# A change to a kernel

A Trainium2 kernel in Tile. Each change is traced through the code before it is run; then its result is given, and at the end why.

## The inputs

From the reference program:

~~~python
D_MODEL = 1024
BATCH = 1
SEQ = 512
DEPTH = 1
MIX_WIDTH = D_MODEL // 2
N_BRANCH = 4
EPS = 1e-6
RWKV_HEAD_DIM = 64
RWKV_HEADS = MIX_WIDTH // RWKV_HEAD_DIM
RWKV_DECAY_LORA = 64
RWKV_A_LORA = 64
RWKV_G_LORA = 128
RWKV_DECAY_SCALE = 0.6065306597
RWKV_GN_EPS = 64e-5
GLA_HEADS = 4
GLA_DK = MIX_WIDTH // 2
GLA_DV = MIX_WIDTH
GLA_GATE_LORA = 16
GLA_TAU = 16.0
GLA_CHUNK = 16
MLSTM_HEADS = 4
MLSTM_DQK = MIX_WIDTH // 2
MLSTM_DV = MIX_WIDTH
MLSTM_CONV = 4
MLSTM_CHUNK = 64
SSD_HEADS = 8
SSD_HEAD_DIM = MIX_WIDTH // SSD_HEADS
SSD_GROUPS = 2
SSD_HPG = SSD_HEADS // SSD_GROUPS
SSD_STATE = 128
SSD_CONV = 4
SSD_CHUNK = 128
SSD_CONV_DIM = MIX_WIDTH + 2 * SSD_GROUPS * SSD_STATE
D_FF = 2816
FFN_CONV = 3
RWKV_IN = 3 * MIX_WIDTH + RWKV_DECAY_LORA + RWKV_A_LORA + RWKV_G_LORA
GLA_IN = 2 * GLA_DK + 2 * GLA_DV + GLA_GATE_LORA
MLSTM_IN = 2 * MLSTM_DQK + 2 * MLSTM_DV + 2 * MLSTM_HEADS
SSD_IN = MIX_WIDTH + SSD_CONV_DIM + SSD_HEADS
GATE_IN = N_BRANCH * D_MODEL
~~~

The reference program's inputs, by name, type and shape:

~~~text
x: float32 [1, 512, 1024]
mix_norm_g: float32 [1, 1024]
w_in: float32 [1, 1024, 10528]
rwkv_mu: float32 [1, 1792]
rwkv_w0: float32 [1, 512]
rwkv_w_up: float32 [1, 64, 512]
rwkv_a0: float32 [1, 512]
rwkv_a_up: float32 [1, 64, 512]
rwkv_g_up: float32 [1, 128, 512]
rwkv_k_k: float32 [1, 512]
rwkv_k_a: float32 [1, 512]
rwkv_r_k: float32 [1, 8, 64]
rwkv_gn_g: float32 [1, 512]
rwkv_gn_b: float32 [1, 512]
gla_f_up: float32 [1, 16, 256]
gla_f_bias: float32 [1, 256]
gla_norm_g: float32 [1, 128]
mlstm_conv_w: float32 [1, 4, 512]
mlstm_conv_b: float32 [1, 512]
mlstm_i_bias: float32 [1, 4]
mlstm_f_bias: float32 [1, 4]
mlstm_norm_g: float32 [1, 512]
ssd_conv_w: float32 [1, 4, 1024]
ssd_conv_b: float32 [1, 1024]
ssd_dt_bias: float32 [1, 8]
ssd_a_log: float32 [1, 8]
ssd_d: float32 [1, 8]
ssd_norm_g: float32 [1, 512]
branch_proj: float32 [1, 4, 512, 1024]
w_out: float32 [1, 1024, 1024]
ffn_norm_g: float32 [1, 1024]
ffn_up: float32 [1, 1024, 5632]
ffn_conv_w: float32 [1, 3, 5632]
ffn_conv_b: float32 [1, 5632]
ffn_down: float32 [1, 2816, 1024]
final_norm_g: float32 [1024]
~~~

## The kernel

This version passes the check below. Parts that the changes do not touch are left out, as marked.

~~~python
from contextlib import ExitStack
import numpy as np
import concourse.bass as bass
import concourse.tile as tile
from concourse import mybir
from concourse._compat import with_exitstack
F32 = mybir.dt.float32
F32R = mybir.dt.float32r
AF = mybir.ActivationFunctionType
ALU = mybir.AluOpType
PSUM = bass.MemoryType.PSUM
DRAM = bass.MemoryType.DRAM
P = 128
T = 512
D = 1024
KD = D // P
MIX = 512
D_FF = 2816
NF = D_FF // P
EPS = 1e-6
GN_EPS = 64e-5
DECAY = 0.6065306597
FA, FB, FC, FD, FG = 0, 1792, 3344, 4888, 6432
HD = 64
C = 64
NCH = T // C
NB = T // P
TAPS = {}
PARTS = None
NW, NWG, NWR = 15, 24, 10
def _head_cols(base, hf, j):
    heads = (4 * hf + j, 4 * hf + 2 + j)
    return np.concatenate([base + h * HD + np.arange(HD) for h in heads])
def _perm():
    return np.concatenate([_head_cols(0, hf, j) for hf in range(2) for j in range(2)])
# ... lines 36 to 39 left out
    for hf in range(2):
# ... lines 41 to 60 left out
FM = _fm_order()
FM_NAMES = list(FM)
FM_AT = {n: i for i, n in enumerate(FM_NAMES)}
TM_COLS = {"gv": FB + 512, "sz": FD, "mv": FC + 512}
TM_AT = {n: 4 * i for i, n in enumerate(TM_COLS)}
_PF = [("mu", 14), ("w0", 4), ("a0", 4), ("kk", 4), ("ka", 4), ("rk", 4), ("gng", 4), ("gnb", 4),
       ("glb", 2), ("glg", 1), ("mcw", 16), ("mcb", 4), ("mng", 4), ("scw", 32), ("scb", 8), ("sng", 4),
       ("fcw", 132), ("fcb", 44), ("smb", 1), ("sma", 1)]
PF_AT, _n = {}, 0
for _name, _k in _PF:
    PF_AT[_name] = _n
    _n += _k
NPF = _n
def _consts():
    s = np.arange(P)[:, None]
    t = np.arange(P)[None, :]
    ident = (s == t).astype(np.float32)
    causal = (s <= t).astype(np.float32)
    bd32 = causal * (s // 32 == t // 32)
    s6, t6 = np.arange(P)[:, None] % 64, np.arange(64)[None, :]
    inc, st = (s6 <= t6).astype(np.float32), (s6 < t6).astype(np.float32)
    maskz = np.concatenate([inc, st, st, inc], axis=1)
    i2 = (s6 == t6).astype(np.float32)
    ob = np.stack([(np.arange(P) < 64), (np.arange(P) >= 64)], axis=1).astype(np.float32)
    return np.ascontiguousarray(np.concatenate([ident, causal, bd32, maskz, i2, ob], axis=1, dtype=np.float32))
_CW = [("ident", 128), ("causal", 128), ("bd32", 128), ("maskz", 256), ("i2", 64), ("ob", 2)]
# ... lines 87 to 90 left out
NC_ = _n
# ... lines 92 to 96 left out
    small = np.zeros((D, P), np.float32)
# ... lines 98 to 103 left out
    wo = f["w_out"][0].reshape(4, 2, P, 2, 512).transpose(3, 0, 2, 1, 4).reshape(8, P, D)
    up = f["ffn_up"][0].reshape(KD, P, 2, NF, P).transpose(3, 2, 1, 0, 4).reshape(2 * NF, P, D)
    dn = f["ffn_down"][0].reshape(NF // 2, 2, P, 2, 512).transpose(3, 0, 2, 1, 4).reshape(NF, P, D)
    pm = _perm()
# ... lines 108 to 116 left out
    rk = f["rwkv_r_k"][0].reshape(-1)
    pf = np.concatenate([
        np.stack(mus, 1), cols(f["rwkv_w0"][0][pm]), cols(f["rwkv_a0"][0][pm]), cols(f["rwkv_k_k"][0][pm]),
        cols(f["rwkv_k_a"][0][pm]), cols(rk[pm]), cols(f["rwkv_gn_g"][0]), cols(f["rwkv_gn_b"][0]),
        cols(f["gla_f_bias"][0]), cols(f["gla_norm_g"][0]),
        np.concatenate([cols(f["mlstm_conv_w"][0][k]) for k in range(4)], 1), cols(f["mlstm_conv_b"][0]), cols(f["mlstm_norm_g"][0]),
        np.concatenate([cols(f["ssd_conv_w"][0][k]) for k in range(4)], 1), cols(f["ssd_conv_b"][0]), cols(f["ssd_norm_g"][0]),
        np.concatenate([cols(f["ffn_conv_w"][0][k]) for k in range(3)], 1), cols(f["ffn_conv_b"][0]), smb, sma], axis=1)
    wau = np.concatenate([f["rwkv_w_up"][0][:, pm], f["rwkv_a_up"][0][:, pm]], axis=0)
    gup = f["rwkv_g_up"][0]
    fup = f["gla_f_up"][0]
# ... lines 128 to 132 left out
def kernel_body(ctx: ExitStack, tc: tile.TileContext, A, out):
    nc = tc.nc
    V, S, G, PE = nc.vector, nc.scalar, nc.gpsimd, nc.tensor
    def on(p):
        return PARTS is None or p in PARTS
    def tap(name, ap):
        if name in TAPS:
            nc.sync.dma_start(TAPS[name], ap)
    cp = ctx.enter_context(tc.tile_pool(name="cp", bufs=1))
    wp = ctx.enter_context(tc.tile_pool(name="wp", bufs=1))
    psd = ctx.enter_context(tc.tile_pool(name="psd", bufs=4, space=PSUM))
    psm = ctx.enter_context(tc.tile_pool(name="psm", bufs=4, space=PSUM))
    dr = ctx.enter_context(tc.tile_pool(name="dr", bufs=1, space=DRAM))
    def pd():
        return psd.tile([P, T], F32, tag="d", name="psd")
    def pm():
        return psm.tile([P, T], F32, tag="m", name="psm")
    cst = cp.tile([P, NC_], F32, name="cst")
    pf = cp.tile([P, NPF], F32, name="pf")
    K = {n: cst[:, a:b] for n, (a, b) in C_AT.items()}
    ident = K["ident"]
    def col(name, i=0, lo=0, hi=P):
        return pf[lo:hi, PF_AT[name] + i:PF_AT[name] + i + 1]
    def split_w(src):
        raw = wp.tile([P, D], F32, tag="raw", name="raw", bufs=2)
        nc.sync.dma_start(raw, src)
        parts = []
        for h in range(2):
            hi = wp.tile([P, 512], F32R, tag="hi", name="hi", bufs=3)
            lo = wp.tile([P, 512], F32R, tag="lo", name="lo", bufs=3)
            hs = slice(512 * h, 512 * h + 512)
            with tc.high_priority(400):
                S.copy(hi, raw[:, hs])
                V.tensor_tensor(lo, raw[:, hs], hi.bitcast(F32), op=ALU.subtract)
            parts.append((hi, lo))
        return parts
    def mm3(ps, lh, ll, rh, rl, first, last):
        PE.matmul(ps, lh, rh, start=first, stop=False)
        PE.matmul(ps, lh, rl, start=False, stop=False)
        PE.matmul(ps, ll, rh, start=False, stop=last)
    x_v = A["x"].rearrange("(b p) d -> p b d", p=P)
    mhalf = cp.tile([P, 32], F32, name="mhalf")
    V.memset(mhalf, -0.5)
    one = cp.tile([P, 1], F32, name="one")
    V.memset(one, 1.0)
    def rpow(dst, src, scale, eps):
        w = src.shape[-1]
        V.tensor_scalar(dst, src, scalar1=scale, scalar2=eps, op0=ALU.mult, op1=ALU.add)
        G.tensor_tensor(dst, dst, mhalf[0:dst.shape[0], 0:w], op=ALU.pow)
    def split_fm(hi, lo, ps):
        S.copy(hi, ps)
        V.tensor_tensor(lo, ps, hi.bitcast(F32), op=ALU.subtract)
    uh = cp.tile([P, KD, T], F32R, name="uh")
    ul = cp.tile([P, KD, T], F32R, name="ul")
    def norm_T(xt, gb, b, pool, dh, dl):
        sq = pool.tile([P, D], F32, tag="sq", name="sq", bufs=1)
        ss = pool.tile([P, 1], F32, tag="ss", name="ss", bufs=2)
        S.activation(sq, xt, AF.Square, accum_out=ss)
        rpow(ss, ss, 1.0 / D, EPS)
        un = pool.tile([P, D], F32, tag="un", name="un", bufs=2)
        V.scalar_tensor_tensor(un, xt, ss, gb, op0=ALU.mult, op1=ALU.mult)
        for q in range(2):
            ps = pm()
# ... lines 196 to 200 left out
    np_ = p0.enter_context(tc.tile_pool(name="np", bufs=1))
    xt = np_.tile([P, NB, D], F32, name="xt")
    nc.sync.dma_start(xt[:, 0], x_v[:, 0])
    g1 = np_.tile([P, D], F32, name="g1")
# ... lines 205 to 214 left out
    mx = ExitStack()
    mp = mx.enter_context(tc.tile_pool(name="mp", bufs=1))
    def fm(name):
        w = split_w(A["wfm"][FM_AT[name]])
        ps = pd()
        for k in range(KD):
            hi, lo = w[k // 4]
            ks = slice((k % 4) * P, (k % 4 + 1) * P)
            mm3(ps, hi[:, ks], lo[:, ks], uh[:, k], ul[:, k], k == 0, k == KD - 1)
        return ps
    def tm(name):
        pss = [pd() for _ in range(NB)]
        for q in range(4):
            w = split_w(A["wtm"][TM_AT[name] + q])
            for kk in range(2):
                hi, lo = w[kk]
                k = 2 * q + kk
                first, last = k == 0, k == KD - 1
                for b in range(NB):
                    bs = slice(b * P, (b + 1) * P)
                    PE.matmul(pss[b], uh[:, k, bs], hi, start=first, stop=False)
                    PE.matmul(pss[b], uh[:, k, bs], lo, start=False, stop=False)
                    PE.matmul(pss[b], ul[:, k, bs], hi, start=False, stop=last)
        return pss
    wpool = [mp, NW]
    def t2(pool=None):
        pl, n = pool or wpool
        return pl.tile([P, T], F32, tag="w", name="w", bufs=n)
    def resets(n):
        m = t2()
        G.memset(m, 1.0)
        G.memset(m[:, 0:T:n], 0.0)
        return m
    wau = mp.tile([P, 512], F32, name="wau")
    nc.scalar.dma_start(wau, A["wau"])
    gup = mp.tile([P, 512], F32, name="gup")
    nc.scalar.dma_start(gup, A["gup"])
    fup = mp.tile([16, 256], F32, name="fup")
    nc.scalar.dma_start(fup, A["fup"])
    dskip = mp.tile([P, 8], F32, name="dskip")
    nc.scalar.dma_start(dskip, A["gvec"][3 * D:3 * D + 8].partition_broadcast(P))
    V.tensor_scalar(dskip, dskip, scalar1=0.5, scalar2=None, op0=ALU.mult)
    omu = mp.tile([P, 14], F32, name="omu")
    V.tensor_scalar(omu, pf[:, PF_AT["mu"]:PF_AT["mu"] + 14], scalar1=-1.0, scalar2=1.0, op0=ALU.mult, op1=ALU.add)
    hwa = mp.tile([P, 8], F32, name="hwa")
    V.tensor_scalar(hwa, pf[:, PF_AT["w0"]:PF_AT["w0"] + 8], scalar1=0.5, scalar2=None, op0=ALU.mult)
    oka = mp.tile([P, 4], F32, name="oka")
    V.tensor_scalar(oka, pf[:, PF_AT["ka"]:PF_AT["ka"] + 4], scalar1=-1.0, scalar2=1.0, op0=ALU.mult, op1=ALU.add)
    hng = mp.tile([P, 5], F32, name="hng")
    V.tensor_scalar(hng[:, 0:1], col("glg"), scalar1=0.5, scalar2=None, op0=ALU.mult)
    V.tensor_scalar(hng[:, 1:5], pf[:, PF_AT["mng"]:PF_AT["mng"] + 4], scalar1=0.5, scalar2=None, op0=ALU.mult)
    rkb = mp.tile([P, 4, HD], F32, name="rkb")
    V.tensor_copy(rkb, pf[:, PF_AT["rk"]:PF_AT["rk"] + 4].unsqueeze(2).to_broadcast([P, 4, HD]))
    merged = [None] * KD
    def out_tiles(i):
        oh = mp.tile([P, 4, T], F32R, tag="oh", name=f"oh{i}", bufs=1)
        ol = mp.tile([P, 4, T], F32R, tag="ol", name=f"ol{i}", bufs=1)
        return oh, ol
    def emit_out(name, os_):
        oh, ol = out_tiles(name)
        for j in range(4):
            S.copy(oh[:, j], os_[j])
            G.tensor_tensor(ol[:, j], os_[j], oh[:, j].bitcast(F32), op=ALU.subtract)
        tap(name + "oh", oh.bitcast(F32))
        tap(name + "ol", ol.bitcast(F32))
        return oh, ol
    def branch(i, oh, ol, kind, mh=None, ml=None):
        w = None
        for j in range(KD):
            if j % 2 == 0:
                w = split_w(A["bp"][i * 4 + j // 2])
            pg = fm(f"gt{i * 8 + j}")
            th = t2()
            S.activation(th, pg, AF.Tanh, scale=0.5)
            ps = pd()
            bh, bl = w[j % 2]
            for k in range(4):
                cs = slice(k * P, (k + 1) * P)
                mm3(ps, bh[:, cs], bl[:, cs], oh[:, k], ol[:, k], k == 0, k == 3)
            if kind == "first":
                merged[j] = mp.tile([P, T], F32, tag="mg", name=f"mg{j}", bufs=KD)
                V.scalar_tensor_tensor(merged[j], th, 1.0, ps, op0=ALU.add, op1=ALU.mult)
            else:
                V.scalar_tensor_tensor(th, th, 1.0, ps, op0=ALU.add, op1=ALU.mult)
                if kind == "mid":
                    G.tensor_tensor(merged[j], merged[j], th, op=ALU.add)
                else:
                    G.tensor_tensor(th, merged[j], th, op=ALU.add)
                    S.copy(mh[:, j], th)
                    G.tensor_tensor(ml[:, j], th, mh[:, j].bitcast(F32), op=ALU.subtract)
    def shift(ps, mi):
        y = t2()
        S.activation(y, ps, AF.Identity, scale=omu[:, mi:mi + 1])
        V.scalar_tensor_tensor(y[:, 1:T], ps[:, 0:T - 1], col("mu", mi), y[:, 1:T], op0=ALU.mult, op1=ALU.add)
        return y
    def rwkv_lo():
        wa = mp.tile([P, T], F32, name="wa")
        ps = fm("wa")
        S.activation(wa, ps, AF.Identity, scale=omu[:, 0:1])
        V.scalar_tensor_tensor(wa[:, 1:T], ps[:, 0:T - 1], col("mu", 0), wa[:, 1:T], op0=ALU.mult, op1=ALU.add)
        S.activation(wa[0:64], wa[0:64], AF.Tanh)
        sg = mp.tile([P, T], F32, name="sg")
        ps = fm("gl")
        S.activation(sg, ps, AF.Identity, scale=omu[:, 1:2])
        V.scalar_tensor_tensor(sg[:, 1:T], ps[:, 0:T - 1], col("mu", 1), sg[:, 1:T], op0=ALU.mult, op1=ALU.add)
        S.activation(sg, sg, AF.Tanh, scale=0.5)
        V.tensor_scalar(sg, sg, scalar1=0.5, scalar2=0.5, op0=ALU.mult, op1=ALU.add)
        return wa, sg
    def rwkv_proj(hf):
        m0 = 2 + 6 * hf
        jt = lambda j: 2 * hf + j
        ks = [shift(fm(f"k{hf}{j}"), m0 + j) for j in range(2)]
        psn = pm()
        for j in range(2):
            sq = t2()
            S.activation(sq, ks[j], AF.Square, scale=col("kk", jt(j)))
            for b in range(NB):
                PE.matmul(psn[:, j * 8 + b:j * 8 + b + 5:4], sq[:, b * P:(b + 1) * P], K["ob"], start=True, stop=True)
        nn = mp.tile([P, 16], F32, tag="nn", name="nn", bufs=1)
        V.tensor_scalar(nn, psn[:, 0:16], scalar1=1e-24, scalar2=None, op0=ALU.max)
        G.tensor_tensor(nn, nn, mhalf[:, 0:16], op=ALU.pow)
        pst = pm()
        PE.transpose(pst[0:16, 0:P], nn, ident)
        nt = mp.tile([16, P], F32, tag="nt", name="nt", bufs=2)
        V.tensor_copy(nt, pst[0:16, 0:P])
        nd = dr.tile([2, 2, T], F32, name=f"nd{hf}")
        nc.sync.dma_start(nd.rearrange("j h (b t) -> (j h b) t", b=NB), nt)
        nb = [t2(), t2()]
        for j in range(2):
            for h2 in range(2):
                nc.sync.dma_start(nb[j][64 * h2:64 * h2 + 64], nd[j, h2, :].partition_broadcast(64))
        rs = [shift(fm(f"r{hf}{j}"), m0 + 2 + j) for j in range(2)]
        vs = []
        for j in range(2):
            ps = fm(f"v{hf}{j}")
            y = t2()
            S.activation(y, ps, AF.Identity, scale=omu[:, m0 + 4 + j:m0 + 5 + j])
            V.scalar_tensor_tensor(y[:, 1:T], ps[:, 0:T - 1], col("mu", m0 + 4 + j), y[:, 1:T], op0=ALU.mult, op1=ALU.add)
            vs.append(y)
        return ks, rs, vs, nb
    def rwkv_half(hf, wa, sg, os_, ks, rs, vs, nb):
        m0 = 2 + 6 * hf
        jt = lambda j: 2 * hf + j
        UV = [None] * NCH
        for pr in range(NCH // 2):
# ... lines 360 to 362 left out
            for par in range(2):
                c = 2 * pr + par
                UV[c] = rp.tile([P, 4, HD], F32, tag="uv", name=f"uv{hf}{c}", bufs=8)
                rr = slice(64 * par, 64 * par + 64)
                S.copy(UV[c][rr].rearrange("p a b -> p (a b)"), psv[rr, 0:256])
        bks, krs, rks = [], [], []
        Dk = rp.tile([P, 2, NCH], F32, tag="Dk", name="Dk", bufs=2)
        rs64 = resets(C)
        for j in range(2):
            jj = jt(j)
            js = slice(jj * P, (jj + 1) * P)
            psw = pm()
            PE.matmul(psw, wau[0:64, js], wa[0:64, :], start=True, stop=True)
            lw = t2()
            S.activation(lw, psw, AF.Tanh, scale=0.5, bias=hwa[:, jj:jj + 1])
            V.tensor_scalar(lw, lw, scalar1=-0.5 * DECAY, scalar2=-0.5 * DECAY, op0=ALU.mult, op1=ALU.add)
            cc = lw
            V.tensor_tensor_scan(cc, data0=rs64, data1=lw, initial=0.0, op0=ALU.mult, op1=ALU.add)
            E3 = t2()
# ... lines 382 to 384 left out
            S.activation(E2, cc, AF.Exp, scale=-1.0)
            psa = pm()
            PE.matmul(psa, wau[64:128, js], wa[64:128, :], start=True, stop=True)
            at = t2()
# ... lines 389 to 396 left out
            bk = rp.tile([P, NCH, P], F32, tag="b4", name="bk", bufs=3)
# ... lines 398 to 401 left out
            kr = rp.tile([P, NCH, 3, C], F32, tag="kr", name="kr", bufs=2)
# ... lines 403 to 415 left out
        for h2 in range(2):
            psb = pm()
            for j in range(2):
                PE.matmul(psb[64 * j:64 * j + 64, :], rkb[64 * h2:64 * h2 + 64, jt(j), :], rks[j][64 * h2:64 * h2 + 64, :], start=True, stop=True)
# ... lines 420 to 422 left out
        lr = dr.tile([64, 32, 64], F32, name=f"lr{hf}")
        zms, GA = [], [None] * NCH
        for pr in range(NCH // 2):
            zm = rp.tile([P, 2, 2, 384], F32, tag="zm", name=f"zm{hf}{pr}", bufs=4)
# ... lines 427 to 444 left out
            for par in range(2):
                c = 2 * pr + par
                a = 64 if par == 0 else 0
                cs = 4 * (par * 4 + pr)
                nc.sync.dma_start(lr[:, cs:cs + 4, :].rearrange("s (j x) t -> s j (x t)", j=2), zm[a:a + 64, par, :, 128:256])
                vr = slice(64 - a, 128 - a)
                psa = pm()
                GA[c] = rp.tile([P, 2, 2, HD], F32, tag="ga", name=f"ga{hf}{c}", bufs=8)
                for h2 in range(2):
                    orow = slice(64 - 64 * h2, 128 - 64 * h2)
                    for j in range(2):
                        o = 128 + 64 * h2
                        PE.matmul(psa[orow, j * HD:(j + 1) * HD], zm[vr, par, j, o:o + 64], UV[c][vr, 2 * h2 + j], start=True, stop=True)
                    S.copy(GA[c][orow, h2].rearrange("p a b -> p (a b)"), psa[orow, 0:128])
                    if c == 0:
                        G.memset(GA[c][64 * h2:64 * h2 + 64, h2], 0.0)
            zms.append(zm)
        Ls = rp.tile([P, 32, 32], F32, tag="b4", name="Ls", bufs=3)
        for i in range(2):
            nc.sync.dma_start(Ls[32 * i:32 * i + 32], lr[32 * i:32 * i + 32, :, 32 * i:32 * i + 32].rearrange("s u t -> u s t"))
        M = rp.tile([P, 32, 32], F32, tag="b4", name="Mi", bufs=3)
        Ls, M = Ls[0:64], M[0:64]
        Mf = M.rearrange("p a b -> p (a b)")
        tmpf = rp.tile([64, 256], F32, tag="Mt", name="Mt", bufs=1)
# ... lines 469 to 477 left out
        mnd = dr.tile([64, 32, 32], F32, name=f"mnd{hf}")
        mtd = dr.tile([64, 32, 32], F32, name=f"mtd{hf}")
        nc.sync.dma_start(mnd, M)
        nc.sync.dma_start(mtd, Ls)
        MT = rp.tile([P, 16, 64], F32, tag="MT", name="MT", bufs=1)
        MN = t2().rearrange("p (u t) -> p u t", u=16)
        G.memset(MT, 0.0)
        for par in range(2):
# ... lines 486 to 495 left out
        for par in range(2):
# ... lines 497 to 507 left out
        Yt = rp.tile([P, NCH, 2, HD], F32, tag="b4", name="Yt", bufs=3)
        for c in range(NCH):
            pr, par = c // 2, c % 2
            a = 64 if par == 0 else 0
            ur = slice(a, a + 64)
            zm, uv, ga = zms[pr], UV[c], GA[c]
            psx = pm()
            x4 = psx.rearrange("p (u t) -> p u t", t=HD)
            for h2 in range(2):
                for j in range(2):
                    PE.matmul(x4[ur, 2 * h2 + j], krs[j][:, c, 2 - 2 * h2], ga[:, h2, j], start=True, stop=True)
            xs = rp.tile([P, 256], F32, tag="xs", name="xs", bufs=2)
            V.tensor_scalar(xs[ur], psx[ur, 0:256], scalar1=-1.0, scalar2=None, op0=ALU.mult)
            for h2 in range(2):
                for j in range(2):
                    PE.matmul(x4[ur, 4 + 2 * h2 + j], MT[ur, pr * 4 + j * 2 + h2, :], xs[ur, (2 * h2 + j) * HD:(2 * h2 + j + 1) * HD], start=True, stop=True)
            V.tensor_copy(uv[ur].rearrange("p a b -> p (a b)"), psx[ur, 256:512])
            for h2 in range(2):
# ... lines 526 to 528 left out
                for j in range(2):
                    js = slice(j * HD, (j + 1) * HD)
                    lz = zm[:, par, j, 0:128] if h2 == 0 else zm[:, par, j, 256:384]
                    if c:
                        ri = krs[j][rr, c, 0:2] if h2 == 0 else krs[j][rr, c, 1:3]
                        PE.matmul(psy[:, js], ri.rearrange("p a b -> p (a b)"), ga[rr, h2, j], start=True, stop=False)
                    PE.matmul(psy[:, js], lz, uv[:, 2 * h2 + j], start=(c == 0), stop=True)
                if c < NCH - 1:
                    V.tensor_tensor(GA[c + 1][rr, h2], psy[rr, 0:128].rearrange("p (j v) -> p j v", j=2),
                                    Dk[rr, :, c:c + 1].to_broadcast([64, 2, HD]), op=ALU.mult)
                S.copy(Yt[yr, c].rearrange("p a b -> p (a b)"), psy[yr, 0:128])
        tap(f"Yt{hf}", Yt)
        m1 = rp.tile([P, 16], F32, tag="gm", name="gm", bufs=1)
        Yv = Yt.rearrange("p c j v -> p (c j) v")
        V.tensor_reduce(m1, Yv, axis=mybir.AxisListType.X, op=ALU.add)
        V.tensor_scalar(m1, m1, scalar1=1.0 / HD, scalar2=None, op0=ALU.mult)
        V.tensor_tensor(Yv, Yv, m1.unsqueeze(2).to_broadcast([P, 16, HD]), op=ALU.subtract)
        sq = rp.tile([P, 16, HD], F32, tag="b4", name="gsq", bufs=3)
        S.activation(sq, Yv, AF.Square)
        v1 = rp.tile([P, 16], F32, tag="gv", name="gv", bufs=1)
        V.tensor_reduce(v1, sq, axis=mybir.AxisListType.X, op=ALU.add)
        rpow(v1, v1, 1.0 / HD, GN_EPS)
        V.tensor_tensor(Yv, Yv, v1.unsqueeze(2).to_broadcast([P, 16, HD]), op=ALU.mult)
        o2 = [t2(), t2()]
        for q in range(2):
# ... lines 554 to 560 left out
        for h2 in range(2):
            jn = 2 * hf + h2
            psg = pm()
            PE.matmul(psg, gup[:, jn * P:(jn + 1) * P], sg, start=True, stop=True)
            G.tensor_tensor(o2[h2], o2[h2], bvs[h2], op=ALU.add)
            V.tensor_tensor(o2[h2], o2[h2], psg, op=ALU.mult)
            os_[jn] = o2[h2]
    smt = mp.tile([P, T], F32, name="smt")
    lsg = mp.tile([P, T], F32, name="lsg")
    def small():
        w = split_w(A["wsm"][0])
        ps = pd()
        for k in range(KD):
            hi, lo = w[k // 4]
            ks = slice((k % 4) * P, (k % 4 + 1) * P)
            mm3(ps, hi[:, ks], lo[:, ks], uh[:, k], ul[:, k], k == 0, k == KD - 1)
        S.activation(smt, ps, AF.Identity, bias=col("smb"))
        ab = t2()
        S.activation(ab, ps, AF.Abs, bias=col("smb"))
        S.activation(ab, ab, AF.Exp, scale=-1.0)
        S.activation(lsg, ab, AF.Ln, bias=one)
    def gla():
        qs, ks, E = [], [], []
        for p in range(2):
            ps = pm()
            PE.matmul(ps, fup[:, p * P:(p + 1) * P], smt[0:16, :], start=True, stop=True)
# ... lines 587 to 600 left out
        for p in range(2):
# ... lines 602 to 614 left out
            dk = mp.tile([P, 16], F32, tag="gdk", name="gdk", bufs=2)
# ... lines 616 to 628 left out
            U = [t2() for _ in range(4)]
# ... lines 630 to 642 left out
            for h2 in range(2):
# ... lines 644 to 662 left out
                o = t2()
# ... lines 664 to 671 left out
        rn = mp.tile([P, 16], F32, tag="grn", name="grn", bufs=1)
# ... lines 673 to 682 left out
    def row_bcast(rn, n, name):
        pst = pm()
        PE.transpose(pst[0:4 * n, 0:P], rn, ident)
        nt = mp.tile([4 * n, P], F32, tag="nt", name="nt", bufs=2)
        V.tensor_copy(nt, pst[0:4 * n, 0:P])
        nd = dr.tile([n, T], F32, name=name)
# ... lines 689 to 695 left out
    def conv4(ps, w, b, n, i):
        y = t2()
        S.activation(y, ps, AF.Identity, scale=col(w, 3 * n + i), bias=col(b, i))
        for k in range(3):
            d = 3 - k
            V.scalar_tensor_tensor(y[:, d:T], ps[:, 0:T - d], col(w, k * n + i), y[:, d:T], op0=ALU.mult, op1=ALU.add)
        th = t2()
        S.activation(th, y, AF.Tanh, scale=0.5)
        V.scalar_tensor_tensor(y, th, 1.0, y, op0=ALU.add, op1=ALU.mult)
        return y
    def mlstm():
        q = [conv4(fm(f"mq{i}"), "mcw", "mcb", 4, i) for i in range(4)]
        fr = slice(64, 68)
        lf, B, g, M = t2(), t2(), t2(), t2()
        V.scalar_tensor_tensor(lf[fr], smt[fr], 0.0, lsg[fr], op0=ALU.min, op1=ALU.subtract)
        ones = t2()
        G.memset(ones, 1.0)
        V.tensor_tensor_scan(B[fr], data0=ones[fr], data1=lf[fr], initial=0.0, op0=ALU.mult, op1=ALU.add)
        S.copy(g[fr], smt[32:36])
        V.tensor_tensor(g[fr], g[fr], B[fr], op=ALU.subtract)
        V.tensor_tensor_scan(M[fr], data0=g[fr], data1=g[fr], initial=0.0, op0=ALU.max, op1=ALU.max)
        V.tensor_tensor(lf[fr], B[fr], M[fr], op=ALU.add)
        V.tensor_scalar(lf[fr], lf[fr], scalar1=-80.0, scalar2=None, op0=ALU.max)
        S.activation(lf[fr], lf[fr], AF.Exp, scale=-1.0)
        md = dr.tile([4, T], F32, name="md")
        nc.sync.dma_start(md, M[fr])
        Mb = []
        for h in range(4):
            mb = t2((ro, NWR))
# ... lines 725 to 730 left out
        gt = mp.tile([P, NB, 8], F32, tag="mgt", name="mgt", bufs=1)
# ... lines 732 to 734 left out
        for b in range(NB):
            v = mp.tile([P, 4, P + 1], F32, tag="w", name="mv", bufs=NW)
# ... lines 737 to 740 left out
        for h in range(4):
# ... lines 742 to 754 left out
            st = mp.tile([P, NB, 2], F32, tag="mst", name="mst", bufs=2)
# ... lines 756 to 778 left out
    def ssd(sp):
        sr = slice(96, 104)
        X = [conv4(fm(f"sx{i}"), "scw", "scb", 8, i) for i in range(8)]
        Bs, Cs = X[4:6], X[6:8]
        dt, ah = t2(), t2()
        V.scalar_tensor_tensor(dt[sr], smt[sr], 0.0, lsg[sr], op0=ALU.max, op1=ALU.add)
        ea = mp.tile([P, 1], F32, name="ea")
        S.activation(ea, col("sma"), AF.Exp)
        V.tensor_scalar(ah[sr], dt[sr], scalar1=ea[sr], scalar2=-1.0, op0=ALU.mult, op1=ALU.mult)
        rs = resets(P)
        V.tensor_tensor_scan(rs[sr], data0=rs[sr], data1=ah[sr], initial=0.0, op0=ALU.mult, op1=ALU.add)
        ah = rs
        ad = dr.tile([8, T], F32, name="ad")
# ... lines 792 to 797 left out
        tk = mp.tile([P, NB, 2, 8], F32, tag="stk", name="stk", bufs=1)
# ... lines 799 to 808 left out
        for b in range(NB):
            bs = slice(b * P, (b + 1) * P)
            ahb = sp.tile([P, 8, P], F32, tag="sab", name="sab", bufs=2)
            nc.sync.dma_start(ahb, ad[:, bs].partition_broadcast(P))
            dtk, atk = tk[:, b, 0], tk[:, b, 1]
            f = mp.tile([P, 5, 8], F32, tag="sf", name="sf", bufs=2)
# ... lines 815 to 838 left out
            Bt = sp.tile([P, 2, P], F32, tag="sbt", name="sbt", bufs=2)
# ... lines 840 to 882 left out
    small()
    outs = {}
    gp_ctx = ExitStack()
    gp = gp_ctx.enter_context(tc.tile_pool(name="gp", bufs=1))
    wpool[:] = [gp, NWG]
    if on("g"):
        outs["g"] = emit_out("g", gla())
    if on("s"):
        o_s = ssd(gp)
    if on("out"):
        branch(1, *outs["g"], "first")
    if on("s"):
        outs["s"] = emit_out("s", o_s)
    wpool[:] = [mp, NW]
    gp_ctx.close()
    rp_ctx = ExitStack()
    rp = rp_ctx.enter_context(tc.tile_pool(name="rp", bufs=1, reuse_waits="tile"))
    if on("r"):
        o_r = [None] * 4
        wa, sg = rwkv_lo()
        pj = rwkv_proj(0)
        rwkv_half(0, wa, sg, o_r, *pj)
        pj = rwkv_proj(1)
    if on("out"):
        branch(3, *outs["s"], "mid")
    if on("r"):
        rwkv_half(1, wa, sg, o_r, *pj)
        outs["r"] = emit_out("r", o_r)
    rp_ctx.close()
    mo_ctx = ExitStack()
    mo = mo_ctx.enter_context(tc.tile_pool(name="mo", bufs=1, side="right", reuse_waits="tile"))
    mh = mo.tile([P, KD, T], F32R, name="mh")
    ml = mo.tile([P, KD, T], F32R, name="ml")
    ro_ctx = ExitStack()
    ro = ro_ctx.enter_context(tc.tile_pool(name="ro", bufs=1, side="right", reuse_waits="tile"))
    if on("m"):
        o_m = mlstm()
    if on("out"):
        branch(0, *outs["r"], "mid")
    if on("m"):
        outs["m"] = emit_out("m", o_m)
    if not on("out"):
        return
    branch(2, *outs["m"], "last", mh, ml)
    ro_ctx.close()
    mx.close()
    hx = ExitStack()
    hp = ctx.enter_context(tc.tile_pool(name="hp", bufs=1, reuse_waits="tile"))
    h2 = hp.tile([P, NB, D], F32, name="h2")
    gb2 = hp.tile([P, D], F32, name="gb2")
    nc.sync.dma_start(gb2, A["gvec"][D:2 * D].partition_broadcast(P))
    gb3 = hp.tile([P, D], F32, name="gb3")
    nc.sync.dma_start(gb3, A["gvec"][2 * D:3 * D].partition_broadcast(P))
    op = hx.enter_context(tc.tile_pool(name="op", bufs=1, reuse_waits="tile"))
    woh = op.tile([P, 16, 512], F32R, name="woh")
    wol = op.tile([P, 16, 512], F32R, name="wol")
    for i in range(8):
        raw = wp.tile([P, D], F32, tag="raw", name="raw", bufs=2)
        nc.sync.dma_start(raw, A["wo"][i])
        r2 = raw.rearrange("p (k c) -> p k c", c=512)
        S.copy(woh[:, 2 * i:2 * i + 2], r2)
        V.tensor_tensor(wol[:, 2 * i:2 * i + 2], r2, woh[:, 2 * i:2 * i + 2].bitcast(F32), op=ALU.subtract)
    for b in range(NB):
        bs = slice(b * P, (b + 1) * P)
        xr = op.tile([P, D], F32, tag="xr", name="xr", bufs=2)
# ... lines 948 to 961 left out
    fp = ctx.enter_context(tc.tile_pool(name="fp", bufs=1, reuse_waits="tile"))
    ah = fp.tile([P, NF, T], F32R, name="ah")
    al = fp.tile([P, NF, T], F32R, name="al")
    def conv3(i, j):
        w = split_w(A["up"][2 * i + j])
        ps = pd()
# ... lines 968 to 972 left out
        y = fp.tile([P, T], F32, tag="y", name="y", bufs=6)
        S.activation(y, ps, AF.Identity, scale=col("fcw", 2 * 44 + n), bias=col("fcb", n))
# ... lines 975 to 982 left out
        G.tensor_tensor(yv, yg, yv, op=ALU.mult)
# ... lines 984 to 1000 left out
    for b in range(NB):
        sq = fp.tile([P, D], F32, tag="sq", name="sq", bufs=2)
        ss = fp.tile([P, 1], F32, tag="ss", name="ss", bufs=4)
# ... lines 1004 to 1007 left out
def kernel(**inputs):
# ... lines 1009 to 1013 left out
    for name, a in packed.items():
        arrays[f"in_{name}_dram"] = a
        aps[name] = nc.dram_tensor(f"in_{name}_dram", a.shape, mybir.dt.from_np(a.dtype), kind="ExternalInput").ap()
    out = nc.dram_tensor("out_0_dram", (1, T, D), F32, kind="ExternalOutput").ap()
# ... lines 1018 to 1022 left out
~~~

## The check

Each version is built for the chip and then run in the instruction-level simulator with its race detector on. The run must end, and the outputs must be finite and agree with the reference within bounds. A version can fail by a data race, a semaphore race, a deadlock, NaN or inf, wrong values, a read of memory that it has not written, or a refusal by the build. The simulator fills memory that was never written with NaN and refuses most reads of bytes that still belong to an earlier tile. Tile gives a tile its slot at its first write; tiles of one tag take their slots in the order in which the code first writes them, while other ready work may be reordered; a deadlock over slots is found when the kernel is built.

## Change 1, to the kernel above

~~~diff
--- before.py
+++ after.py
@@ -26,8 +26,9 @@
 NCH = T // C
 NB = T // P
 TAPS = {}
+NRAW = 3
 PARTS = None
-NW, NWG, NWR = 15, 24, 10
+NW, NWG, NWS, NWM, NTH = 13, 15, 22, 21, 2
 def _head_cols(base, hf, j):
     heads = (4 * hf + j, 4 * hf + 2 + j)
     return np.concatenate([base + h * HD + np.arange(HD) for h in heads])
@@ -154,16 +155,16 @@
     def col(name, i=0, lo=0, hi=P):
         return pf[lo:hi, PF_AT[name] + i:PF_AT[name] + i + 1]
     def split_w(src):
-        raw = wp.tile([P, D], F32, tag="raw", name="raw", bufs=2)
-        nc.sync.dma_start(raw, src)
         parts = []
         for h in range(2):
+            hs = slice(512 * h, 512 * h + 512)
+            raw = wp.tile([P, 512], F32, tag="raw", name="raw", bufs=NRAW)
+            nc.sync.dma_start(raw, src[:, hs])
             hi = wp.tile([P, 512], F32R, tag="hi", name="hi", bufs=3)
             lo = wp.tile([P, 512], F32R, tag="lo", name="lo", bufs=3)
-            hs = slice(512 * h, 512 * h + 512)
             with tc.high_priority(400):
-                S.copy(hi, raw[:, hs])
-                V.tensor_tensor(lo, raw[:, hs], hi.bitcast(F32), op=ALU.subtract)
+                S.copy(hi, raw)
+                V.tensor_tensor(lo, raw, hi.bitcast(F32), op=ALU.subtract)
             parts.append((hi, lo))
         return parts
     def mm3(ps, lh, ll, rh, rl, first, last):
@@ -189,7 +190,7 @@
         ss = pool.tile([P, 1], F32, tag="ss", name="ss", bufs=2)
         S.activation(sq, xt, AF.Square, accum_out=ss)
         rpow(ss, ss, 1.0 / D, EPS)
-        un = pool.tile([P, D], F32, tag="un", name="un", bufs=2)
+        un = pool.tile([P, D], F32, tag="un", name="un", bufs=1)
         V.scalar_tensor_tensor(un, xt, ss, gb, op0=ALU.mult, op1=ALU.mult)
         for q in range(2):
             ps = pm()
@@ -212,8 +213,7 @@
     p0.close()
     tap("uh", uh.bitcast(F32))
     tap("ul", ul.bitcast(F32))
-    mx = ExitStack()
-    mp = mx.enter_context(tc.tile_pool(name="mp", bufs=1))
+    mp = ctx.enter_context(tc.tile_pool(name="mp", bufs=1))
     def fm(name):
         w = split_w(A["wfm"][FM_AT[name]])
         ps = pd()
@@ -245,12 +245,6 @@
         G.memset(m, 1.0)
         G.memset(m[:, 0:T:n], 0.0)
         return m
-    wau = mp.tile([P, 512], F32, name="wau")
-    nc.scalar.dma_start(wau, A["wau"])
-    gup = mp.tile([P, 512], F32, name="gup")
-    nc.scalar.dma_start(gup, A["gup"])
-    fup = mp.tile([16, 256], F32, name="fup")
-    nc.scalar.dma_start(fup, A["fup"])
     dskip = mp.tile([P, 8], F32, name="dskip")
     nc.scalar.dma_start(dskip, A["gvec"][3 * D:3 * D + 8].partition_broadcast(P))
     V.tensor_scalar(dskip, dskip, scalar1=0.5, scalar2=None, op0=ALU.mult)
@@ -263,12 +257,12 @@
     hng = mp.tile([P, 5], F32, name="hng")
     V.tensor_scalar(hng[:, 0:1], col("glg"), scalar1=0.5, scalar2=None, op0=ALU.mult)
     V.tensor_scalar(hng[:, 1:5], pf[:, PF_AT["mng"]:PF_AT["mng"] + 4], scalar1=0.5, scalar2=None, op0=ALU.mult)
-    rkb = mp.tile([P, 4, HD], F32, name="rkb")
-    V.tensor_copy(rkb, pf[:, PF_AT["rk"]:PF_AT["rk"] + 4].unsqueeze(2).to_broadcast([P, 4, HD]))
     merged = [None] * KD
+    def ob():
+        return mp.tile([P, T], F32, tag="ob", name="ob", bufs=4)
     def out_tiles(i):
-        oh = mp.tile([P, 4, T], F32R, tag="oh", name=f"oh{i}", bufs=1)
-        ol = mp.tile([P, 4, T], F32R, tag="ol", name=f"ol{i}", bufs=1)
+        oh = br.tile([P, 4, T], F32R, tag="oh", name=f"oh{i}", bufs=1)
+        ol = br.tile([P, 4, T], F32R, tag="ol", name=f"ol{i}", bufs=1)
         return oh, ol
     def emit_out(name, os_):
         oh, ol = out_tiles(name)
@@ -284,7 +278,7 @@
             if j % 2 == 0:
                 w = split_w(A["bp"][i * 4 + j // 2])
             pg = fm(f"gt{i * 8 + j}")
-            th = t2()
+            th = br.tile([P, T], F32, tag="th", name="th", bufs=NTH)
             S.activation(th, pg, AF.Tanh, scale=0.5)
             ps = pd()
             bh, bl = w[j % 2]
@@ -292,7 +286,7 @@
                 cs = slice(k * P, (k + 1) * P)
                 mm3(ps, bh[:, cs], bl[:, cs], oh[:, k], ol[:, k], k == 0, k == 3)
             if kind == "first":
-                merged[j] = mp.tile([P, T], F32, tag="mg", name=f"mg{j}", bufs=KD)
+                merged[j] = br.tile([P, T], F32, tag="mg", name=f"mg{j}", bufs=KD)
                 V.scalar_tensor_tensor(merged[j], th, 1.0, ps, op0=ALU.add, op1=ALU.mult)
             else:
                 V.scalar_tensor_tensor(th, th, 1.0, ps, op0=ALU.add, op1=ALU.mult)
@@ -307,13 +301,23 @@
         S.activation(y, ps, AF.Identity, scale=omu[:, mi:mi + 1])
         V.scalar_tensor_tensor(y[:, 1:T], ps[:, 0:T - 1], col("mu", mi), y[:, 1:T], op0=ALU.mult, op1=ALU.add)
         return y
+    rs64, W = [None], {}
     def rwkv_lo():
-        wa = mp.tile([P, T], F32, name="wa")
+        rs64[0] = rp.tile([P, T], F32, name="rs64")
+        G.memset(rs64[0], 1.0)
+        G.memset(rs64[0][:, 0:T:C], 0.0)
+        W["wau"] = rp.tile([P, 512], F32, name="wau")
+        nc.scalar.dma_start(W["wau"], A["wau"])
+        W["gup"] = rp.tile([P, 512], F32, name="gup")
+        nc.scalar.dma_start(W["gup"], A["gup"])
+        W["rkb"] = rp.tile([P, 4, HD], F32, name="rkb")
+        V.tensor_copy(W["rkb"], pf[:, PF_AT["rk"]:PF_AT["rk"] + 4].unsqueeze(2).to_broadcast([P, 4, HD]))
+        wa = rp.tile([P, T], F32, name="wa")
         ps = fm("wa")
         S.activation(wa, ps, AF.Identity, scale=omu[:, 0:1])
         V.scalar_tensor_tensor(wa[:, 1:T], ps[:, 0:T - 1], col("mu", 0), wa[:, 1:T], op0=ALU.mult, op1=ALU.add)
         S.activation(wa[0:64], wa[0:64], AF.Tanh)
-        sg = mp.tile([P, T], F32, name="sg")
+        sg = rp.tile([P, T], F32, name="sg")
         ps = fm("gl")
         S.activation(sg, ps, AF.Identity, scale=omu[:, 1:2])
         V.scalar_tensor_tensor(sg[:, 1:T], ps[:, 0:T - 1], col("mu", 1), sg[:, 1:T], op0=ALU.mult, op1=ALU.add)
@@ -352,6 +356,7 @@
             V.scalar_tensor_tensor(y[:, 1:T], ps[:, 0:T - 1], col("mu", m0 + 4 + j), y[:, 1:T], op0=ALU.mult, op1=ALU.add)
             vs.append(y)
         return ks, rs, vs, nb
+    last_pe = [None]
     def rwkv_half(hf, wa, sg, os_, ks, rs, vs, nb):
         m0 = 2 + 6 * hf
         jt = lambda j: 2 * hf + j
@@ -367,24 +372,25 @@
                 S.copy(UV[c][rr].rearrange("p a b -> p (a b)"), psv[rr, 0:256])
         bks, krs, rks = [], [], []
         Dk = rp.tile([P, 2, NCH], F32, tag="Dk", name="Dk", bufs=2)
-        rs64 = resets(C)
         for j in range(2):
             jj = jt(j)
             js = slice(jj * P, (jj + 1) * P)
             psw = pm()
-            PE.matmul(psw, wau[0:64, js], wa[0:64, :], start=True, stop=True)
+            with tc.issue_after(last_pe[0]) if last_pe[0] is not None else ExitStack():
+                PE.matmul(psw, W["wau"][0:64, js], wa[0:64, :], start=True, stop=True)
             lw = t2()
             S.activation(lw, psw, AF.Tanh, scale=0.5, bias=hwa[:, jj:jj + 1])
             V.tensor_scalar(lw, lw, scalar1=-0.5 * DECAY, scalar2=-0.5 * DECAY, op0=ALU.mult, op1=ALU.add)
             cc = lw
-            V.tensor_tensor_scan(cc, data0=rs64, data1=lw, initial=0.0, op0=ALU.mult, op1=ALU.add)
+            V.tensor_tensor_scan(cc, data0=rs64[0], data1=lw, initial=0.0, op0=ALU.mult, op1=ALU.add)
             E3 = t2()
             S.activation(E3, cc, AF.Exp)
             V.tensor_copy(Dk[:, j], E3[:, C - 1:T:C])
             E2 = cc
             S.activation(E2, cc, AF.Exp, scale=-1.0)
             psa = pm()
-            PE.matmul(psa, wau[64:128, js], wa[64:128, :], start=True, stop=True)
+            with tc.issue_after(last_pe[0]) if last_pe[0] is not None else ExitStack():
+                PE.matmul(psa, W["wau"][64:128, js], wa[64:128, :], start=True, stop=True)
             at = t2()
             S.activation(at, psa, AF.Tanh, scale=0.5, bias=hwa[:, 4 + jj:5 + jj])
             V.tensor_scalar(at, at, scalar1=0.5, scalar2=0.5, op0=ALU.mult, op1=ALU.add)
@@ -416,7 +422,7 @@
         for h2 in range(2):
             psb = pm()
             for j in range(2):
-                PE.matmul(psb[64 * j:64 * j + 64, :], rkb[64 * h2:64 * h2 + 64, jt(j), :], rks[j][64 * h2:64 * h2 + 64, :], start=True, stop=True)
+                PE.matmul(psb[64 * j:64 * j + 64, :], W["rkb"][64 * h2:64 * h2 + 64, jt(j), :], rks[j][64 * h2:64 * h2 + 64, :], start=True, stop=True)
             bv = t2()
             V.tensor_tensor(bv, psb, vs[h2], op=ALU.mult)
             bvs.append(bv)
@@ -447,17 +453,6 @@
                 a = 64 if par == 0 else 0
                 cs = 4 * (par * 4 + pr)
                 nc.sync.dma_start(lr[:, cs:cs + 4, :].rearrange("s (j x) t -> s j (x t)", j=2), zm[a:a + 64, par, :, 128:256])
-                vr = slice(64 - a, 128 - a)
-                psa = pm()
-                GA[c] = rp.tile([P, 2, 2, HD], F32, tag="ga", name=f"ga{hf}{c}", bufs=8)
-                for h2 in range(2):
-                    orow = slice(64 - 64 * h2, 128 - 64 * h2)
-                    for j in range(2):
-                        o = 128 + 64 * h2
-                        PE.matmul(psa[orow, j * HD:(j + 1) * HD], zm[vr, par, j, o:o + 64], UV[c][vr, 2 * h2 + j], start=True, stop=True)
-                    S.copy(GA[c][orow, h2].rearrange("p a b -> p (a b)"), psa[orow, 0:128])
-                    if c == 0:
-                        G.memset(GA[c][64 * h2:64 * h2 + 64, h2], 0.0)
             zms.append(zm)
         Ls = rp.tile([P, 32, 32], F32, tag="b4", name="Ls", bufs=3)
         for i in range(2):
@@ -506,17 +501,34 @@
                 PE.matmul(p2[a:a + 32, u], Y2[a + 32:a + 64, u], MT[a + 32:a + 64, u, 32:64], start=True, stop=True)
             S.activation(MT[a:a + 32, :, 32:64], p2[a:a + 32], AF.Copy, scale=-1.0)
         Yt = rp.tile([P, NCH, 2, HD], F32, tag="b4", name="Yt", bufs=3)
+        def make_ga(c):
+            pr, par = c // 2, c % 2
+            a = 64 if par == 0 else 0
+            vr = slice(64 - a, 128 - a)
+            psa = pm()
+            GA[c] = rp.tile([P, 2, 2, HD], F32, tag="ga", name=f"ga{hf}{c}", bufs=2)
+            for h2 in range(2):
+                orow = slice(64 - 64 * h2, 128 - 64 * h2)
+                for j in range(2):
+                    o = 128 + 64 * h2
+                    PE.matmul(psa[orow, j * HD:(j + 1) * HD], zms[pr][vr, par, j, o:o + 64], UV[c][vr, 2 * h2 + j], start=True, stop=True)
+                S.copy(GA[c][orow, h2].rearrange("p a b -> p (a b)"), psa[orow, 0:128])
+                if c == 0:
+                    G.memset(GA[c][64 * h2:64 * h2 + 64, h2], 0.0)
+        make_ga(0)
         for c in range(NCH):
             pr, par = c // 2, c % 2
             a = 64 if par == 0 else 0
             ur = slice(a, a + 64)
+            if c < NCH - 1:
+                make_ga(c + 1)
             zm, uv, ga = zms[pr], UV[c], GA[c]
             psx = pm()
             x4 = psx.rearrange("p (u t) -> p u t", t=HD)
             for h2 in range(2):
                 for j in range(2):
                     PE.matmul(x4[ur, 2 * h2 + j], krs[j][:, c, 2 - 2 * h2], ga[:, h2, j], start=True, stop=True)
-            xs = rp.tile([P, 256], F32, tag="xs", name="xs", bufs=2)
+            xs = rp.tile([P, 256], F32, tag="xs", name="xs", bufs=1)
             V.tensor_scalar(xs[ur], psx[ur, 0:256], scalar1=-1.0, scalar2=None, op0=ALU.mult)
             for h2 in range(2):
                 for j in range(2):
@@ -532,7 +544,7 @@
                     if c:
                         ri = krs[j][rr, c, 0:2] if h2 == 0 else krs[j][rr, c, 1:3]
                         PE.matmul(psy[:, js], ri.rearrange("p a b -> p (a b)"), ga[rr, h2, j], start=True, stop=False)
-                    PE.matmul(psy[:, js], lz, uv[:, 2 * h2 + j], start=(c == 0), stop=True)
+                    last_pe[0] = PE.matmul(psy[:, js], lz, uv[:, 2 * h2 + j], start=(c == 0), stop=True).ins
                 if c < NCH - 1:
                     V.tensor_tensor(GA[c + 1][rr, h2], psy[rr, 0:128].rearrange("p (j v) -> p j v", j=2),
                                     Dk[rr, :, c:c + 1].to_broadcast([64, 2, HD]), op=ALU.mult)
@@ -549,7 +561,7 @@
         V.tensor_reduce(v1, sq, axis=mybir.AxisListType.X, op=ALU.add)
         rpow(v1, v1, 1.0 / HD, GN_EPS)
         V.tensor_tensor(Yv, Yv, v1.unsqueeze(2).to_broadcast([P, 16, HD]), op=ALU.mult)
-        o2 = [t2(), t2()]
+        o2 = [ob(), ob()]
         for q in range(2):
             ps = pm()
             for c in range(4):
@@ -561,10 +573,12 @@
         for h2 in range(2):
             jn = 2 * hf + h2
             psg = pm()
-            PE.matmul(psg, gup[:, jn * P:(jn + 1) * P], sg, start=True, stop=True)
+            PE.matmul(psg, W["gup"][:, jn * P:(jn + 1) * P], sg, start=True, stop=True)
             G.tensor_tensor(o2[h2], o2[h2], bvs[h2], op=ALU.add)
             V.tensor_tensor(o2[h2], o2[h2], psg, op=ALU.mult)
             os_[jn] = o2[h2]
+    fup = mp.tile([16, 256], F32, name="fup")
+    nc.scalar.dma_start(fup, A["fup"])
     smt = mp.tile([P, T], F32, name="smt")
     lsg = mp.tile([P, T], F32, name="lsg")
     def small():
@@ -660,7 +674,7 @@
                         b0, c0 = (n - 1) // 4, (n - 1) % 4
                         cs = slice(32 * n, 32 * n + 32)
                         PE.matmul(pso[:, cs], U[c0][rr, b0 * P:(b0 + 1) * P], qb[rr, cs], start=False, stop=(ci == 3))
-                o = t2()
+                o = ob()
                 S.copy(o, pso)
                 os_.append(o)
         psq = pm()
@@ -693,8 +707,8 @@
             nc.sync.dma_start(r, nd[h].partition_broadcast(P))
             res.append(r)
         return res
-    def conv4(ps, w, b, n, i):
-        y = t2()
+    def conv4(ps, w, b, n, i, pool=None):
+        y = t2(pool)
         S.activation(y, ps, AF.Identity, scale=col(w, 3 * n + i), bias=col(b, i))
         for k in range(3):
             d = 3 - k
@@ -721,7 +735,7 @@
         nc.sync.dma_start(md, M[fr])
         Mb = []
         for h in range(4):
-            mb = t2((ro, NWR))
+            mb = t2()
             nc.sync.dma_start(mb, md[h].partition_broadcast(P))
             Mb.append(mb)
         pst = pm()
@@ -733,7 +747,7 @@
         pv = tm("mv")
         vt = []
         for b in range(NB):
-            v = mp.tile([P, 4, P + 1], F32, tag="w", name="mv", bufs=NW)
+            v = pM.tile([P, 4, P + 1], F32, tag="w", name="mv", bufs=NWM)
             S.copy(v[:, :, 0:P], pv[b].rearrange("p (h v) -> p h v", h=4))
             G.memset(v[:, :, P:P + 1], 1.0)
             vt.append(v)
@@ -880,68 +894,78 @@
             S.activation(o, ps, AF.Copy, scale=col("sng", i))
             os_.append(o)
         return os_
-    small()
     outs = {}
-    gp_ctx = ExitStack()
-    gp = gp_ctx.enter_context(tc.tile_pool(name="gp", bufs=1))
-    wpool[:] = [gp, NWG]
-    if on("g"):
-        outs["g"] = emit_out("g", gla())
-    if on("s"):
-        o_s = ssd(gp)
-    if on("out"):
-        branch(1, *outs["g"], "first")
-    if on("s"):
-        outs["s"] = emit_out("s", o_s)
-    wpool[:] = [mp, NW]
-    gp_ctx.close()
-    rp_ctx = ExitStack()
-    rp = rp_ctx.enter_context(tc.tile_pool(name="rp", bufs=1, reuse_waits="tile"))
+    def region(name, n, **kw):
+        c = ExitStack()
+        p = c.enter_context(tc.tile_pool(name=name, bufs=1, reuse_waits="tile", **kw))
+        wpool[:] = [p, n]
+        return c
+    rp_ctx = region("rp", NW)
+    rp = wpool[0]
+    o_r = [None] * 4
     if on("r"):
-        o_r = [None] * 4
         wa, sg = rwkv_lo()
         pj = rwkv_proj(0)
         rwkv_half(0, wa, sg, o_r, *pj)
+    cA = region("gA", NWG, side="right")
+    small()
+    if on("g"):
+        o_g = gla()
+    cA.close()
+    br_ctx = region("br", 0, side="right")
+    br = wpool[0]
+    if on("g"):
+        outs["g"] = emit_out("g", o_g)
+    wpool[:] = [rp, NW]
+    if on("r"):
         pj = rwkv_proj(1)
+        rwkv_half(1, wa, sg, o_r, *pj)
     if on("out"):
-        branch(3, *outs["s"], "mid")
+        branch(1, *outs["g"], "first")
     if on("r"):
-        rwkv_half(1, wa, sg, o_r, *pj)
         outs["r"] = emit_out("r", o_r)
     rp_ctx.close()
-    mo_ctx = ExitStack()
-    mo = mo_ctx.enter_context(tc.tile_pool(name="mo", bufs=1, side="right", reuse_waits="tile"))
-    mh = mo.tile([P, KD, T], F32R, name="mh")
-    ml = mo.tile([P, KD, T], F32R, name="ml")
-    ro_ctx = ExitStack()
-    ro = ro_ctx.enter_context(tc.tile_pool(name="ro", bufs=1, side="right", reuse_waits="tile"))
+    cS = region("pS", NWS)
+    pS = wpool[0]
+    if on("s"):
+        o_s = ssd(pS)
+    if on("out"):
+        branch(0, *outs["r"], "mid")
+    if on("s"):
+        outs["s"] = emit_out("s", o_s)
+    cS.close()
+    cM = region("pM", NWM, side="right")
+    pM = wpool[0]
     if on("m"):
         o_m = mlstm()
     if on("out"):
-        branch(0, *outs["r"], "mid")
+        branch(3, *outs["s"], "mid")
     if on("m"):
         outs["m"] = emit_out("m", o_m)
+    cM.close()
     if not on("out"):
         return
+    mo_ctx = ExitStack()
+    mo = mo_ctx.enter_context(tc.tile_pool(name="mo", bufs=1, reuse_waits="tile"))
+    mh = mo.tile([P, KD, T], F32R, name="mh")
+    ml = mo.tile([P, KD, T], F32R, name="ml")
     branch(2, *outs["m"], "last", mh, ml)
-    ro_ctx.close()
-    mx.close()
+    br_ctx.close()
     hx = ExitStack()
-    hp = ctx.enter_context(tc.tile_pool(name="hp", bufs=1, reuse_waits="tile"))
+    hp = ctx.enter_context(tc.tile_pool(name="hp", bufs=1, side="right", reuse_waits="tile"))
     h2 = hp.tile([P, NB, D], F32, name="h2")
     gb2 = hp.tile([P, D], F32, name="gb2")
     nc.sync.dma_start(gb2, A["gvec"][D:2 * D].partition_broadcast(P))
     gb3 = hp.tile([P, D], F32, name="gb3")
     nc.sync.dma_start(gb3, A["gvec"][2 * D:3 * D].partition_broadcast(P))
-    op = hx.enter_context(tc.tile_pool(name="op", bufs=1, reuse_waits="tile"))
+    op = hx.enter_context(tc.tile_pool(name="op", bufs=1, side="right", reuse_waits="tile"))
     woh = op.tile([P, 16, 512], F32R, name="woh")
     wol = op.tile([P, 16, 512], F32R, name="wol")
-    for i in range(8):
-        raw = wp.tile([P, D], F32, tag="raw", name="raw", bufs=2)
-        nc.sync.dma_start(raw, A["wo"][i])
-        r2 = raw.rearrange("p (k c) -> p k c", c=512)
-        S.copy(woh[:, 2 * i:2 * i + 2], r2)
-        V.tensor_tensor(wol[:, 2 * i:2 * i + 2], r2, woh[:, 2 * i:2 * i + 2].bitcast(F32), op=ALU.subtract)
+    for i in range(16):
+        raw = wp.tile([P, 512], F32, tag="raw", name="raw", bufs=NRAW)
+        nc.sync.dma_start(raw, A["wo"][i // 2][:, (i % 2) * 512:(i % 2 + 1) * 512])
+        S.copy(woh[:, i], raw)
+        V.tensor_tensor(wol[:, i], raw, woh[:, i].bitcast(F32), op=ALU.subtract)
     for b in range(NB):
         bs = slice(b * P, (b + 1) * P)
         xr = op.tile([P, D], F32, tag="xr", name="xr", bufs=2)
~~~

### Trace

1. Hunks, in diff order.
   - Constants: `NRAW = 3`; `NW, NWG, NWS, NWM, NTH = 13, 15, 22, 21, 2`; `NWR` goes.
   - `split_w`: `raw` becomes [P, 512], 3 slots, one load per half.
   - `norm_T`: `un` goes from 2 slots to 1.
   - `mp` is entered on `ctx`; `mx` goes.
   - `wau`, `gup`, `rkb`, `wa`, `sg` and a new `rs64` move to `rp`; `fup` is declared later in `mp`.
   - `ob()`: new tag "ob" in `mp`, `bufs=4`, 2048 B each.
   - `oh`, `ol`, `mg` and the new tag "th" live in `br`.
   - `rwkv_half`: `issue_after(last_pe[0])` on two matmuls; `GA` is built by `make_ga`, 2 slots instead of 8; `xs` has 1 slot; `o2 = [ob(), ob()]`.
   - `gla`: `o = ob()`. `conv4` gains `pool`; `mb` uses the current pool; `mv` goes to `pM`.
   - Driver: regions rp, gA, br, pS, pM; `rwkv_half(0)` now precedes `gla()`. Tail: `wo` is loaded in 16 halves; `hp` and `op` move to the right side.

2. `split_w`. Each half has its own `raw`, loaded from `src[:, hs]` before `S.copy(hi, raw)` and the subtract. In `branch`, `w` holds two `hi` slots while `fm` takes a third. Its second half takes that slot once k = 0..3 have been read, so three slots still progress. The `wo` loop covers i = 0..15, and `woh[:, i]` is column half i % 2 of row block i // 2, the same mapping as `2 * i:2 * i + 2`. Closed.

3. `make_ga` with two "ga" slots. Before the loop c = 0 is made. In trip 0, c = 1 is made and fills slot two. In trip 1, c = 2 needs the slot of c = 0, whose last readers are trip 0's psx and psy matmuls, already emitted. Trip 7 makes none. Each `S.copy` of a half and the `V.tensor_tensor(GA[c + 1][rr, h2], ...)` write opposite partition halves, and both precede in code the matmuls that read that `ga`, so those dependencies are tracked. `UV[c][vr]` is the half opposite to `uv[ur]`. For c = 0 the memset follows the copies. Closed. `xs` with one slot only waits on the previous trip's matmuls.

4. `issue_after`. For hf = 0, `last_pe[0]` is None and an empty `ExitStack()` stands in. For hf = 1 it is the final psy matmul of half 0, earlier in the code on the same engine. The edge points backwards and closes no cycle by itself.

5. Names. `rp` and `br` are assigned before `rwkv_lo` and `out_tiles` use them. `pM` is set before `mlstm`, and `W` is filled in `rwkv_lo` before either half. `fup` is loaded before `gla`. After `br_ctx = region("br", 0, ...)` the pool is reset by `wpool[:] = [rp, NW]`, before the next printed `t2()`.

6. Space while rp and br are both open, in bytes, from printed tiles.
   - cp: 2824 + 1164 + 128 + 4 + 32768 = 36888.
   - wp: 9 × 2048 = 18432.
   - mp: ob 8192, smt and lsg 4096, fup 1024, nt 1024, small ones about 1184: about 15520.
   - rp: w 26624, constants and `wa`/`sg` 11264, uv 8192, b4 12288, kr 12288, zm 24576, MT 4096, ga 2048, Mt and xs 2048, Dk and sums 256: 103680.
   - br: 16384 + 16384 + 4096 = 36864.

   The total is about 211384, against about 212992 (the Trainium skill's SBUF page gives roughly 208 KiB usable). The printed tiles fit by about 1.6 KB; hidden tiles and padding leave this an open small risk, not a finding.

7. The "ob" tag. Who takes its four slots, in code order? `rwkv_half(0, ...)` runs first and writes two, `o2[0]` and `o2[1]`. They are stored by `os_[jn] = o2[h2]` into `o_r[0]` and `o_r[1]`. Their last readers are `S.copy(oh[:, j], os_[j])` and the G subtract in `emit_out("r", o_r)`, after `rwkv_half(1, ...)`. Two slots are thus held for that whole span.

8. `gla()` comes next. Its loop over p in range(2) and h2 in range(2) executes `o = ob()`, `S.copy(o, pso)`, `os_.append(o)` four times. First and second trips: slots three and four. Third trip: a slot is needed while r0, r1, g0 and g1 hold all four.

9. Could g0 be released before g2 is written? After the loop there is one `psq = pm()` and one `rn` of [P, 16], which is four heads by four blocks. `row_bcast(rn, n, name)` then feeds the normalisation. The body between is left out. The printed shape gives one statistic tile covering all four heads, and `emit_out("g", o_g)` copies four entries of the returned list after `cA.close()`. Tiles of the closed `gA` would not suit that, and the move to `ob()` in `mp` serves exactly that life. So g0 and g1 stay live until after g2 and g3 have entered `rn`, and on to `emit_out("g")`.

10. Could r0 be released instead? Its release needs `emit_out("r")`, which writes an `oh` of tag "oh" with `bufs=1` in `br`. That slot is held by `ohg` until `branch(1, *outs["g"], "first")` has read it, and `ohg` in turn needs all four GLA outputs. Also, `rwkv_half(1)` takes two more "ob" tiles, which come after g2 and g3 in first-write order. So g2 waits for r0, r0 waits for `emit_out("r")`, and that waits for g2. Reordering ready work does not help, because first writes of one tag keep code order.

11. Does the old order explain four slots? With `gla` first and `emit_out("g")` before any half, four would do. The new order needs 2 + 4 = 6 live at once. After g is emitted, r needs only four, so the shortfall sits at the third GLA head. In the passing code these came from `t2()`, in `gp` with 24 slots and in `mp` with 15, so no such cycle existed.

12. Remaining places. `br` opens on the right after `gA` closes; `pM` opens on the right above `br` and closes before it; `hp` opens on the right after `br` closes. The order is stack-like. `merged` and "th" live in `br` until after `branch(2)`. The slot needs of ssd and mlstm lie partly in left-out lines and are not judged.

13. Weighing. The slot cycle on "ob" holds on every schedule, since it follows from counts and code order. The space margin is only possible trouble, and the printed sum fits. The forecast is a deadlock over slots, found when the kernel is built: the third `ob()` of `gla` can never get its slot.

Verdict before the run: it deadlocks (chance of passing: 4 in 100).

### Result

The version deadlocked.

~~~text
DeadlockException: Deadlock detected!
Tile ob_1821 (needed by I-1822, InstTensorCopy from kernel.py::678) is waiting for a slot of tag 'ob' (without tag= or offset=, a tile's tag is its name) of pool 'mp' (bufs=4); all of that tag's slots are held by ob_1180, ob_1181, ob_1608, ob_1637.
Tile psd_2088 (needed by I-2089, InstMatmult from kernel.py::171) is waiting for a slot of tag 'd' of pool 'psd' (bufs=4); all of that tag's slots are held by psd_1906, psd_1948, psd_1990, psd_2032.
Tile hi_2124 (needed by I-2126, InstTensorCopy from kernel.py::166) is waiting for a slot of tag 'hi' (without tag= or offset=, a tile's tag is its name) of pool 'wp' (bufs=3); all of that tag's slots are held by hi_2078, hi_2084, hi_2118.
Tile raw_2224 (needed by I-2225, InstDMACopy from kernel.py::162) is waiting for a slot of tag 'raw' (without tag= or offset=, a tile's tag is its name) of pool 'wp' (bufs=3); all of that tag's slots are held by raw_2122, raw_2184, raw_2190.
If the tiles on a line above must be live at the same time, raise bufs= for their tag or give some of them another tag.
  line 1042, in kernel: with tile.TileContext(nc) as tc:
~~~

## Trying a fix

Steps 7 to 10 found this: ob_1180 and ob_1181 are half 0's `o2`, ob_1608 and ob_1637 GLA's first two outputs, and ob_1821 the third. A repair can house GLA's four elsewhere until `emit_out("g")`; `rp` stays open, whereas `bufs=6` adds 4096 B to step 6's total.

~~~diff
--- before.py
+++ after.py
@@ -675,5 +675,5 @@
                         cs = slice(32 * n, 32 * n + 32)
                         PE.matmul(pso[:, cs], U[c0][rr, b0 * P:(b0 + 1) * P], qb[rr, cs], start=False, stop=(ci == 3))
-                o = ob()
+                o = t2((rp, NW))
                 S.copy(o, pso)
                 os_.append(o)
~~~

Half 0's "w" tiles die with that half, so GLA's four get slots among the 13 of `rp` and leave at `emit_out("g")`, before `rwkv_proj(1)` asks. "ob" then serves only the four RWKV outputs. No byte is added. The old 15 slots held half 0's `o2` and a reset tile during half 1, so 13 should do. Left-out tiles, the tail's space and the untried regions remain the main risk. Chance of passing: 70 in 100.

The patched version passed the check.

The run confirms that GLA's four outputs fit among the 13 "w" slots of `rp`, and that space, slots and values hold; the patched version was not run on a chip. The patch cures the fault and keeps the regions. Until `emit_out("g", o_g)`, those outputs share the 13 "w" slots of `rp` with the tiles of half 0 and `rwkv_proj(1)`. That half 0's "w" tiles die with it rested partly on left-out lines. Housing GLA's four elsewhere is one repair, not the only one: housing the RWKV outputs elsewhere would also bring the count on "ob" down to four.

## Why change 1 failed

The rule is a count: tiles of one tag that must be live together may not outnumber its `bufs`. That slots go out in first-write order comes from the check's text; that a tile holds its slot to its last reader is not stated there, but the message's four holders fit it. Before the change these tiles came from `t2()`, with 24 slots in `gp` for GLA and 15 in `mp` for RWKV, so neither branch's outputs could block the other's.

On a chip. The build stops while the instructions are being ordered, so no program exists and nothing reaches a chip.

The trace in hindsight. The forecast was right. One detail of step 3 is false, without effect on the verdict: the psy matmuls read `ga` only under `if c:`, so in trip 0 only the psx matmuls read it. Steps 7 to 11 decided it.

Step 9 rested partly on left-out lines of `gla`, where g0 and g1 must stay live; the message supports it, since both were still held. The space risk that step 6 left open is now settled: the patched version adds no bytes to its sum and passed.

To carry over. When a change puts other tiles under a tag, lowers its `bufs` or alters the order of the calls that write its tiles, count the tiles of that tag that must be live at once, from first write to last reader in the new call order, and compare that with `bufs`.
